# A change to a kernel

A Trainium2 kernel in raw Bass. Each change is traced through the code before it is run; then its result is given, and at the end why.

## The inputs

From the reference program:

~~~python
D_MODEL = 1024
BATCH = 1
SEQ = 512
DEPTH = 2
MIX_WIDTH = D_MODEL
GDN_HEADS = 4
GDN_DK = D_MODEL // 8
GDN_DV = D_MODEL // 8
GDN_CONV = 4
GDN_CHUNK = 64
GDN_QK = GDN_HEADS * GDN_DK
GDN_V = GDN_HEADS * GDN_DV
SC_WIDTH = D_MODEL // 4
SC_CONV = 3
DIFF_HEADS = 4
DIFF_DV = D_MODEL // 16
DIFF_DQK = DIFF_DV // 2
DIFF_QK = DIFF_HEADS * 2 * DIFF_DQK
DIFF_V = DIFF_HEADS * DIFF_DV
ATTN_BLOCK = 128
REL_BUCKETS = 32
REL_MAX_DIST = 128
PEER_HEADS = 8
PEER_KEYS = 128
PEER_EXPERTS = PEER_KEYS * PEER_KEYS
PEER_TOPK = 16
PEER_DKEY = D_MODEL // 4
PEER_BLOCK = 128
EPS = 1e-6
IN_SPLITS = (GDN_QK, GDN_QK, GDN_V, GDN_V, GDN_HEADS, GDN_HEADS,
             SC_WIDTH, SC_WIDTH, SC_WIDTH,
             DIFF_QK, DIFF_QK, DIFF_V)
IN_WIDTH = 2 * GDN_QK + 2 * GDN_V + 2 * GDN_HEADS + 3 * SC_WIDTH + 2 * DIFF_QK + DIFF_V
kernel_name = 'hybrid_gdn_shortconv_diffattn_peer'
_drawn_inputs = setup_inputs
def setup_inputs(seed: int = 0) -> dict:
    key = jax.random.key(seed)
    ks = jax.random.split(key, 20)
    f32 = jnp.float32
    def nrm(k, shape, scale):
        return jax.random.normal(k, shape, f32) * scale
    dt = jnp.exp(jax.random.uniform(ks[6], (DEPTH, GDN_HEADS), f32, math.log(1e-3), math.log(1e-1)))
    return {
        'x': nrm(ks[0], (BATCH, SEQ, D_MODEL), 1.0),
        'rel_bias': nrm(ks[1], (REL_BUCKETS, DIFF_HEADS), 0.5),
        'attn_norm': 1.0 + nrm(ks[2], (DEPTH, D_MODEL), 0.02),
        'w_in': nrm(ks[3], (DEPTH, D_MODEL, IN_WIDTH), D_MODEL ** -0.5),
        'gdn_conv': nrm(ks[4], (DEPTH, GDN_CONV, 2 * GDN_QK + GDN_V), GDN_CONV ** -0.5),
        'gdn_a_log': jnp.log(jax.random.uniform(ks[5], (DEPTH, GDN_HEADS), f32, 1.0, 16.0)),
        'gdn_dt_bias': dt + jnp.log(-jnp.expm1(-dt)),
        'gdn_out_norm': 1.0 + nrm(ks[7], (DEPTH, GDN_DV), 0.02),
        'sc_conv': nrm(ks[8], (DEPTH, SC_CONV, SC_WIDTH), SC_CONV ** -0.5),
        'diff_q_norm': 1.0 + nrm(ks[9], (DEPTH, DIFF_DQK), 0.02),
        'diff_k_norm': 1.0 + nrm(ks[10], (DEPTH, DIFF_DQK), 0.02),
        'diff_lambda': nrm(ks[11], (DEPTH, 4, DIFF_DQK), 0.1),
        'diff_subln': 1.0 + nrm(ks[12], (DEPTH, DIFF_DV), 0.02),
        'w_out': nrm(ks[13], (DEPTH, MIX_WIDTH, D_MODEL), MIX_WIDTH ** -0.5),
        'ffn_norm': 1.0 + nrm(ks[14], (DEPTH, D_MODEL), 0.02),
        'peer_wq': nrm(ks[15], (DEPTH, D_MODEL, PEER_HEADS * PEER_DKEY), D_MODEL ** -0.5),
        'peer_keys': nrm(ks[16], (DEPTH, PEER_HEADS, 2, PEER_KEYS, PEER_DKEY // 2), (PEER_DKEY // 2) ** -0.5),
        'peer_u': nrm(ks[17], (DEPTH, PEER_EXPERTS, D_MODEL), D_MODEL ** -0.5),
        'peer_v': nrm(ks[18], (DEPTH, PEER_EXPERTS, D_MODEL), 0.25),
    }
def setup_inputs(seed=0):
    import zlib
    import numpy as np
    out = dict(_drawn_inputs(seed))
    spreads = {}
    factors = {'gdn_out_norm': 3.085, 'diff_q_norm': 3.234, 'diff_k_norm': 3.213, 'diff_subln': 3.407}
    for name, (base, spread) in spreads.items():
        noise = np.random.default_rng([zlib.crc32(name.encode()), seed]).standard_normal(out[name].shape)
        drawn = base * np.exp(spread * noise) if base else spread * noise
        out[name] = jnp.asarray(drawn.astype(out[name].dtype))
    for name, factor in factors.items():
        out[name] = (out[name] * factor).astype(out[name].dtype)
    return out
~~~

## The kernel

This version passes the check below. Parts that the changes do not touch are left out, as marked.

~~~python
import math
from contextlib import ExitStack
import concourse.bass as bass
import numpy as np
from concourse import mybir
P = 128
D = 1024
SEQ = 512
DEPTH = 2
TILES = SEQ // P
PAIRS = DEPTH * TILES
KC = D // P
# ... lines 13 to 16 left out
IN_W = 3592
C_Z, C_B, C_A, C_SC, C_DQ, C_DV = 1536, 2048, 2052, 2056, 2824, 3336
BLK = IN_W // 8
BUCKETS = 32
# ... lines 21 to 23 left out
GW = 1024
STRIP = 896
# ... lines 26 to 33 left out
SLOTS = 16
LEVELS = 7
WSLOTS = 4
W_ITEMS = 28
PG, PA, P_CW, P_SW, P_ON, P_QG, P_SUB, P_NA, P_DT, P_LAM, P_OFF = 0, 1024, 1032, 1080, 1086, 1214, 1278, 1342, 1346, 1350, 1351
P_W = 1352
PROJ = {"solo": (["nT0", "nT1"] + [f"pj{b}" for b in range(4)], [f"pj{b}" for b in range(4, 8)]),
        "lead": (["nT0", "nT1", "kT0", "kT1"] + [f"{n}{b}" for b in range(4) for n in ("pj", "pk")], [f"{n}{b}" for b in range(4, 8) for n in ("pj", "pk")]),
        "follow": ([], [])}
MIXERS = (["sT0", "sT1", "gcum", "grow"]
          + ["cN0", "cN1", "cN2", "qhT", "khT", "kbT", "kk", "qk", "qgT", "X0"]
          + [f"{n}{m}" for m in range(1, LEVELS - 1) for n in ("X", "D", "DT")] + ["dT", "X6", "DT6"]
          + ["wT", "vn", "oo", "sn", "lg00", "lg01", "yT"]
          + [n for h in range(1, 4) for n in (f"lg{h}0", f"lg{h}1", f"aT{h-1}", f"pv{h-1}")] + ["aT3", "pv3", "zT"]
# ... lines 48 to 56 stand in the diff
    "follow": "n0:LUUUUUUV pj0:UUUU pj1:UUUU pj2:UUUU pj3:UUUU xT:UUV pj4:UU pj5:UUV pj6:UU pj7:UUV conv:UUV cN:UUV kbT:UUV "
              "X0:UUV L1:UUUV L2:UU L3:UUV L4:UU L5:UUV L6:UUU vn:UUUUUUU sn:UUUV y:GSH at1:CUUUU at2:UUUUUVV at3:UUUUUVV pv3:UUUUUVV op0:UUUUUUUUUV op1:UUUUUU nm:UU "
              "wq0:UUUUUUU wq1:UUUUUUU wq2:UUUUUUU wq3:UUUUUUUV " + SELECT,
    None: "end:L" + "UUUUUV" * 12 + "UUUUGUUUUSHUUUUC" + "UUUUV" * 14 + "GVVC" + "V" * NV}
def sequence(plan, first=False):
    out, row, n = [], 0, dict.fromkeys("ULHGCS", 0)
    n["V"] = EARLY
    for part in plan.split():
        where, kinds = part.split(":")
        for kind in kinds:
            if not (first and kind == "V" and n["V"] < NV):
                out.append((where, kind, n[kind], row))
                row += {"U": 1, "V": UNIT}.get(kind, 0)
            n[kind] += 1
    assert n["U"] == K and n["V"] in (2 * NV + EARLY, 3 * NV) and [n[k] for k in "LHGCS"] == [1, 1, 2, 2, 1] and row % SLOTS == 0
# ... lines 72 to 91 stand in the diff
          diff_k_norm, diff_lambda, diff_subln, w_out, ffn_norm, peer_wq, peer_keys, peer_u, peer_v,
          bucket_onehot, out, strip_scr, keys_scr, par_scr, proj_scr):
    f32, i32, u32 = mybir.dt.float32, mybir.dt.int32, mybir.dt.uint32
    ALU = mybir.AluOpType
# ... lines 96 to 98 left out
    with ctx:
# ... lines 100 to 103 left out
        hbuf = sb("hbuf", TILES * D)
        ring = sb("ring", SLOTS * D)
# ... lines 106 to 108 left out
        nT = sb("nT", D)
        n2A = sb("n2A", D)
        proj, projB = sb("proj", IN_W), sb("projB", IN_W)
# ... lines 112 to 129 left out
        ar = sb("arena", 5672)
        work = [ctx.enter_context(nc.psum_tensor(f"work{b}", [P, 512], f32)) for b in range(BANKS)]
        accs = ctx.enter_context(nc.psum_tensor("accs", [P, D], f32))
        n2U = ctx.enter_context(nc.psum_tensor("n2U", [P, D], f32))
        acc = [accs[:, 512 * c:512 * c + 512] for c in range(2)]
        idle = acc + [n2U[:, 512 * c:512 * c + 512] for c in range(2)]
        step_names = ["var_ready", "sd_ready", "h_copied", "ssq_ready",
# ... lines 137 to 141 left out
        late_names = ["dve_chain", "normed", "par_loaded", "keys_loaded", "gates_arg", "gates_exp", "gelu_ready", "coef_ready"]
# ... lines 143 to 148 left out
        S = Turn([{n: sem(f"{n}_{p}") for n in late_names} for p in range(2)], {n: sem(n) for n in step_names})
        full = Turn([[sem(f"bank_full{b}_{p}") for b in range(BANKS)] for p in range(2)])
        free = Turn([[sem(f"bank_free{b}_{p}") for b in range(BANKS)] for p in range(2)])
        TURN = {"solo": 0, "lead": 0, "follow": 1, None: 0}
# ... lines 153 to 157 left out
        row_in = [sem(f"row{r}") for r in range(SLOTS)]
        usedU, usedV, idx_ready, idxR_ready, blocks_ready = sem("usedU"), sem("usedV"), sem("idx_ready"), sem("idxR_ready"), sem("blocks_ready")
        wrow = [sem(f"weights{i}") for i in range(WSLOTS)]
# ... lines 161 to 166 left out
        pro_strip, pro_gain, pro_taps, pro_rest = sem("pro_strip"), sem("pro_gain"), sem("pro_taps"), sem("pro_rest")
# ... lines 168 to 177 left out
        conv_x, conv_y, sT, xs, tapv = ar[:, 0:1572], ar[:, 1572:3108], ar[:, 3108:3876], ar[:, 3876:4136], ar[:, 4136:5672]
        sq, kb, qhT, khT, kbT, qgT = ar[:, 0:1024], ar[:, 1024:1536], ar[:, 1536:2048], ar[:, 2048:2560], ar[:, 2560:3072], ar[:, 3072:3584]
        et, lt, xm, mxa = ar[:, 3584:4096], ar[:, 4096:4608], ar[:, 4608:5120], ar[:, 5120:5632]
        mxb, tm = ar[:, 0:512], ar[:, 512:1024]
        ttm = proj[:, 0:512]
        gbc, nwT, vnew, osb = proj[:, 0:512], kbT, xm, mxa
        qn, kn, vb = proj[:, 0:512], proj[:, 512:1024], proj[:, 1024:1536]
        nTk = ar[:, 3108:4132]
# ... lines 186 to 192 stand in the diff
        ssq, var, sd, rstd = small[:, 0:16], small[:, 16:32], small[:, 32:48], small[:, 48:64]
        beta, xa, g, ga1, ga2 = small[:, 64:68], small[:, 68:72], small[:, 72:76], small[:, 76:80], small[:, 80:84]
        gc, gl, eg, egl, ed, gdif = small[:, 84:88], small[:, 88:92], small[:, 92:96], small[:, 96:100], small[:, 100:104], small[:, 104:108]
        lmax, lneg, lsum, lrec = small[:, 108:116], small[:, 116:124], small[:, 124:132], small[:, 132:140]
        lcoef, ccur, gsum = small[:, 140:144], small[:, 144:145], small[:, 146:154]
        grec, coff = small[:, 154:162], small[:, 162:163]
        w_in_d = w_in.rearrange("l (k p) n -> l p k n", p=P)
        w_out_d = w_out.rearrange("l (k p) n -> l p k n", p=P)
        wq_d = peer_wq.rearrange("l (k p) n -> l p k n", p=P)
        uT = peer_u.rearrange("l e d -> (l e) d")
        vT = peer_v.rearrange("l e d -> (l e) d")
        def wslot(i, n):
            s = (i % WSLOTS) * 2048
# ... lines 206 to 212 stand in the diff
            step(PAIRS, None, True)
        def items_before(t, mode):
            if mode == "solo":
                return W_ITEMS * t
            both = 2 * W_ITEMS - FIRST_ITEM["follow"]
            return both // 2 * (t - int(mode == "follow")) + (2 * W_ITEMS - both) + (W_ITEMS if mode == "follow" else 0)
        mode = ["solo"]
        def raw():
            return projB if mode[0] == "follow" else proj
        def par_of(l):
            return (par[:], par1)[l]
        def order(a, first):
            return ORDER["first" if first else a]
# ... lines 226 to 233 left out
        def row_count(t, row, first):
            return 16 * (row // SLOTS + 1 + (0 if first else 2 * K // SLOTS * (t - 1) - UNIT * (NV - EARLY) // SLOTS))
# ... lines 236 to 239 left out
        def _(sp):
            h3, x3 = hbuf[:].rearrange("p (t d) -> p t d", t=TILES), x[0].rearrange("(t p) d -> p t d", p=P)
# ... lines 242 to 245 left out
            def tables():
# ... lines 247 to 250 left out
                for h in range(4):
                    src = strip_scr[h].rearrange("p n -> (p n)")[127:127 + P * (GW - 1)].rearrange("(p n) -> p n", n=GW - 1)[:, 0:STRIP]
                    sp.dma_start(strip[:, h * STRIP:(h + 1) * STRIP], src).then_inc(pro_strip, 16)
                sp.wait_ge(pro_done, 1)
                sp.wait_ge(pro_ffn, 32)
                sp.dma_start(par_scr[1], par1).then_inc(pro_scr, 16)
                sp.wait_ge(pro_keyT, 8)
# ... lines 258 to 264 stand in the diff
                    if first and i == 20:
# ... lines 266 to 273 stand in the diff
                        src, n, half, b = wq_d, 512, i % 2, (i - 20) // 2
# ... lines 275 to 281 stand in the diff
            out_d = out[0].rearrange("(t p) d -> p t d", p=P)
            sp.wait_ge(out_ready, 1)
            sp.dma_start(out_d[:, 0:TILES - 1], h3[:, 0:TILES - 1]).then_inc(out_done, 16)
            sp.wait_ge(out_ready, 2)
            sp.dma_start(out_d[:, TILES - 1:TILES], h3[:, TILES - 1:TILES]).then_inc(out_done, 16)
            sp.wait_ge(out_done, 32)
        @block.gpsimd
        def _(pool):
# ... lines 290 to 309 left out
            for l in range(DEPTH):
                if l:
                    pool.dma_start(par_of(l)[:, PA:PA + KC], attn_norm[l].rearrange("(k p) -> p k", p=P), allow_slow_non_contiguous=True).then_inc(pro_misc, 16)
                for d, src in ((P_ON, gdn_out_norm[l]), (P_QG, diff_q_norm[l]), (P_QG + 32, diff_k_norm[l]), (P_SUB, diff_subln[l]),
                               (P_NA, gdn_a_log[l]), (P_DT, gdn_dt_bias[l])):
                    w = src.shape[0]
                    pool.dma_start(par_of(l)[:, d:d + w], src.partition_broadcast(P)).then_inc(pro_misc, 16)
# ... lines 317 to 321 left out
            for l in range(DEPTH):
                pool.dma_start(par_of(l)[:, PG:PG + D], ffn_norm[l].partition_broadcast(P)).then_inc(pro_ffn, 16)
            def slot_free(t, first, row, before, seen):
                if row >= SLOTS:
                    tt, (kind, n) = t, before[row - SLOTS]
                elif first:
                    return
                else:
                    tt, (kind, n) = t - 1, LAST[row]
                if seen.get((kind, row < SLOTS), -1) >= n:
                    return
                seen[kind, row < SLOTS] = n
                if kind == "U":
# ... lines 335 to 338 left out
            def gather(table, idx, row):
                s = row % SLOTS
                nc.gpsimd.indirect_dma_start(ring[:, s * D:(s + 1) * D], None, table, bass.IndirectOffsetOnAxis(ap=idx, axis=0)).then_inc(row_in[s], 16)
            def step(t, a, gathered, first=False):
                if not gathered:
                    return
                before, seen = rows_of(order(a, first)), {}
                for _, kind, n, row in order(a, first):
                    if kind == "U":
                        if n % HALF == 0:
                            pool.wait_ge(idx_ready, 2 * t - 1 + n // HALF)
                            pool.sem_inc(drained_tick, 1)
                        slot_free(t, first, row, before, seen)
                        gather(uT, idxU[:, n:n + 1], row)
                    if kind == "V":
                        if n == EARLY or n % NV == 0:
                            pool.wait_ge(idxR_ready, 2 * (t - 1) + n // NV)
                            pool.sem_inc(drained_tick, 1)
                        for r in range(UNIT):
                            slot_free(t, first, row + r, before, seen)
                            kk = UNIT * unit_of(n) + r
                            gather(vT, idxR[:, kk:kk + 1], row + r)
            schedule(pool, step)
        @block.scalar
        def _(act):
            now = [0]
            def filled(name):
                b, o = BANK[mode[0]][name]
                if name in PRODUCTS[mode[0]]:
                    act.wait_ge(w_used, items_before(now[0], mode[0]) + PRODUCTS[mode[0]][name] - FIRST_ITEM[mode[0]] + 2)
                else:
                    act.wait_ge(full[b], FULL[mode[0]][name])
                return work[b]
            def empty(name, dst, cols, scale=None, src=None):
                w = filled(name)
                s = w[:, 0:cols] if src is None else src(w)
                kw = {} if scale is None else {"scale": scale}
                nc.scalar.activation(dst, s, ACT.Copy, **kw).then_inc(free[BANK[mode[0]][name][0]], 1)
            def got(name, dst):
                empty(name, dst, 512)
            def got_normed(name, dst, i):
                w = filled(name)
                for k in range(4):
                    ins = nc.scalar.activation(dst[:, P * k:P * k + P], w[:, P * k:P * k + P], ACT.Copy, scale=par[:, PA + 4 * i + k:PA + 4 * i + k + 1])
                ins.then_inc(free[BANK[mode[0]][name][0]], 1)
            roots = [0]
            def root(n):
                roots[0] += 1
                act.wait_ge(S["var_ready"], roots[0])
                nc.scalar.activation(sd[:, 0:n], var[:, 0:n], ACT.Sqrt).then_inc(S["sd_ready"], 1)
# ... lines 389 to 392 left out
                    act.wait_ge(S["coef_ready"], q // NV)
                for r in range(UNIT):
                    d, kk = UNIT * (q % WBUFS) + r, UNIT * unit_of(q) + r
                    nc.scalar.activation(wv[:, d * QUARTER:(d + 1) * QUARTER], stack[:], ACT.Copy, scale=coefR[:, kk:kk + 1]).then_inc(blocks_ready, 1)
# ... lines 397 to 407 stand in the diff
                    root(1)
                mix("n1")
                if lead:
                    act.wait_ge(S["h_copied"], 2)
                    nc.scalar.activation(proj[:, 2048:3072], n2A[:], ACT.Square, accum_out=ssq[:, 0:1]).then_inc(S["ssq_ready"], 1)
                    root(1)
                if not follow:
                    for i in range(2):
                        got_normed(f"nT{i}", nT[:, 512 * i:512 * i + 512], i)
                if lead:
                    for i in range(2):
                        got_normed(f"kT{i}", nTk[:, 512 * i:512 * i + 512], i)
                def proj_out(b):
                    mix(f"pj{b}")
                    if follow:
                        return
                    empty(f"pj{b}", proj[:, b * BLK:(b + 1) * BLK], BLK)
                    if lead:
                        empty(f"pk{b}", projB[:, b * BLK:(b + 1) * BLK], BLK)
                for b in range(4):
                    proj_out(b)
                for i in range(3):
                    empty(f"xT{i}", v3(conv_x, 12, 131)[:, 4 * i:4 * i + 4, 3:131], 512, src=lambda w: v3(w[:], 4, P))
                mix("xT")
# ... lines 432 to 444 left out
                empty("sT1", sT[:, 512:768], 256)
                mix("conv")
                empty("gcum", small[:, 84:92], 8)
# ... lines 448 to 453 left out
                for i in range(3):
                    got(f"cN{i}", proj[:, 512 * i:512 * i + 512])
                mix("cN")
                root(8)
                mix("kbT")
                got("qhT", qhT)
                got("khT", khT)
                got("kbT", kbT)
                got("qgT", qgT)
                mix("X0")
                for m in range(1, LEVELS):
                    mix(f"L{m}")
                    if m == 3:
                        root(16)
                    if m == LEVELS - 1:
# ... lines 469 to 472 left out
                        nc.scalar.activation(kdst, v3(w[:, 256:512], 2, P), ACT.Copy).then_inc(free[BANK[mode[0]]["dT"][0]], 1)
                        nc.scalar.activation(vcache[:, bass.ds(jj * 256, 256)], raw()[:, C_DV:C_DV + 256], ACT.Copy).then_inc(S["kv_stored"], 1)
                    got(f"X{m}", xm)
                empty("wT", nwT, 512, scale=-1.0)
                got("vn", vnew)
                got("oo", osb)
                mix("vn")
                mix("sn")
                root(4)
# ... lines 482 to 487 left out
                got("yT", nT[:, 0:512])
                mix("y")
                for h in range(4):
                    for m in range(2):
                        act.wait_ge(S["lg_ready"], 2 * h + m + 1)
                        o = ((h % 2) * 2 + m) * 512
                        nc.scalar.activation(lgs[:, o:o + 512], lgs[:, o:o + 512], ACT.Exp, bias=lneg[:, 2 * h + m:2 * h + m + 1],
                                             accum_out=lsum[:, 2 * h + m:2 * h + m + 1]).then_inc(S["exp_ready"], 1)
                    if h:
                        mix(f"at{h}")
                        got(f"aT{h-1}", aTs[:, 512 * ((h - 1) % 2):512 * ((h - 1) % 2) + 512])
                        empty(f"pv{h-1}", od[:, 64 * (h - 1):64 * h], 64)
                got("aT3", aTs[:, 512:1024])
                empty("pv3", od[:, 192:256], 64)
                mix("pv3")
                root(4)
                empty("zT", nT[:, 768:1024], 256)
# ... lines 505 to 508 left out
                    act.wait_ge(pro_scr, 16 * 7)
                act.dma_start(keysT, keys_scr[bass.ds(layer(j), 1)].rearrange("o p n -> p (o n)")).then_inc(S["keys_loaded"], 16)
                mix("nm")
                act.wait_ge(S["h_copied"], {"solo": 2, "lead": 3, "follow": 1}[mode[0]])
                nc.scalar.activation(junk, n2A[:], ACT.Square, accum_out=ssq[:, 0:1]).then_inc(S["ssq_ready"], 1)
# ... lines 514 to 519 stand in the diff
                    for s in stale()[i::4]:
                        act.sem_clear(s)
                for i in range(4):
                    got(f"qT{i}", qTp[:, 512 * i:512 * i + 512])
# ... lines 524 to 546 stand in the diff
                act.sem_inc(met, 1)
            def exps():
                act.wait_ge(pro_misc, 16 * 17)
                for l in range(DEPTH):
# ... lines 551 to 563 left out
            def prepare(name):
                if name == "pj2":
                    exps()
                if name == "conv":
                    strips_out()
                if name in ("at1", "at2"):
# ... lines 570 to 573 left out
            def step(t, a, gathered, first=False):
                mode[0] = a
                turn(a, first)
                def mix(name):
                    if not gathered:
                        prepare(name)
                    for where, kind, n, _ in order(a, first):
                        if gathered and where == name and kind == "V":
                            blocks_to(t, first, n)
# ... lines 583 to 590 stand in the diff
        @block.tensor
        def _(pe):
            def fill(name):
                b, o = BANK[mode[0]][name]
# ... lines 595 to 597 left out
            def filled(name, ins):
                ins.then_inc(full[BANK[mode[0]][name][0]], 1)
            def out_of(name):
                b, o = BANK[mode[0]][name]
                pe.wait_ge(free[b], o)
            def flip(name, blocks, cols=P):
                w = fill(name)
                for i, s in enumerate(blocks):
                    ins = nc.tensor.transpose(w[:, i * P:(i + 1) * P], s, ident[:])
                filled(name, ins)
            def blocks(ap, n):
                return [ap[:, i * P:(i + 1) * P] for i in range(n)]
# ... lines 610 to 614 left out
            def rows_v(t, first, q, row):
# ... lines 616 to 618 left out
                for r in range(UNIT):
                    pe.wait_ge(row_in[(row + r) % SLOTS], row_count(t, row + r, first))
                for c in range(2):
                    for r in range(UNIT):
                        d, s = UNIT * (q % WBUFS) + r, (row + r) % SLOTS
                        ins = nc.tensor.matmul(acc[c][quarter(r), :], wv[:, d * QUARTER:(d + 1) * QUARTER], ring[:, s * D + 512 * c:s * D + 512 * c + 512],
                                               start=(unit_of(q) == 0), stop=(unit_of(q) == 2 * NV - 1))
                ins.then_inc(usedV, 1)
            def product(j, names, i0, n):
                for name, left in zip(names, (nT, nTk)):
                    w = fill(name)
                    for half in range(2):
                        i = i0 + half
                        pe.wait_ge(wrow[i % WSLOTS], 16 // WSLOTS * items_before(j, mode[0]) + 16 * ((i - FIRST_ITEM[mode[0]]) // WSLOTS + 1))
                        for k in range(4):
                            kc = 4 * half + k
                            ins = nc.tensor.matmul(w[:, 0:n], left[:, kc * P:(kc + 1) * P], wslot(i, n)[:, k, :], start=(kc == 0), stop=(kc == 7))
                        if name == names[-1]:
                            ins.then_inc(w_used, 1)
                    if name != names[-1]:
                        filled(name, ins)
            def stage_a(j, mix):
                mix("n0")
                mix("n1")
                lead, follow = mode[0] == "lead", mode[0] == "follow"
                if not follow:
                    pe.wait_ge(S["normed"], 1)
                    for i in range(2):
                        flip(f"nT{i}", blocks(proj[:, 512 * i:512 * i + 512], 4))
                if lead:
                    pe.wait_ge(S["normed"], 2)
                    for i in range(2):
                        flip(f"kT{i}", blocks(n2A[:, 512 * i:512 * i + 512], 4))
                for n in {"solo": ("nT0", "nT1"), "lead": ("nT0", "nT1", "kT0", "kT1"), "follow": ()}[mode[0]]:
                    out_of(n)
                for b in range(8):
                    if not follow:
                        product(j, (f"pj{b}", f"pk{b}") if lead else (f"pj{b}",), 2 * b, BLK)
                    mix(f"pj{b}")
                    if b == 3:
                        if not follow:
                            for i in range(4):
                                out_of(f"pj{i}")
                        for i in range(3):
                            flip(f"xT{i}", blocks(raw()[:, 512 * i:512 * i + 512], 4))
                        mix("xT")
                if not follow:
                    for b in range(4, 8):
                        out_of(f"pj{b}")
                flip("sT0", blocks(raw()[:, C_SC:C_SC + 512], 4))
                flip("sT1", blocks(raw()[:, C_SC + 512:C_SC + 768], 2))
                mix("conv")
# ... lines 671 to 677 left out
                for i in range(3):
                    flip(f"cN{i}", blocks(conv_y[:, 512 * i:512 * i + 512], 4))
                mix("cN")
                pe.wait_ge(S["qk_scaled"], 1)
                flip("qhT", blocks(qn, 4))
                flip("khT", blocks(kn, 4))
                pe.wait_ge(S["kb_ready"], 1)
                flip("kbT", blocks(kb, 4))
                mix("kbT")
                for n in ("qhT", "khT", "kbT"):
                    out_of(n)
                heads("kk", [(khT[:, h * P:(h + 1) * P], kbT[:, h * P:(h + 1) * P]) for h in range(GH)])
                heads("qk", [(khT[:, h * P:(h + 1) * P], qhT[:, h * P:(h + 1) * P]) for h in range(GH)])
                pe.wait_ge(S["qg_ready"], 1)
                flip("qgT", blocks(qn, 4))
                pe.wait_ge(S["mx_ready"], 1)
                heads("X0", [(mxa[:, h * P:(h + 1) * P], ident[:]) for h in range(GH)])
                mix("X0")
                for m in range(1, LEVELS):
                    mx = (mxa, mxb)[m % 2]
                    if m == LEVELS - 1:
                        pe.wait_ge(S["dqk_ready"], 1)
                        flip("dT", blocks(raw()[:, C_DQ:C_DQ + 512], 4))
                    pe.wait_ge(S["mx_ready"], m + 1)
                    out_of(f"D{m-1}" if m > 1 else "X0")
                    heads(f"X{m}", [(mx[:, h * P:(h + 1) * P], tm[:, h * P:(h + 1) * P]) for h in range(GH)])
                    mix(f"L{m}")
                    out_of(f"X{m}")
                    if m == 1:
                        pe.wait_ge(S["TT_ready"], 1)
                    else:
                        out_of(f"DT{m-1}")
                    if m < LEVELS - 1:
                        heads(f"D{m}", [(ttm[:, h * P:(h + 1) * P], xm[:, h * P:(h + 1) * P]) for h in range(GH)])
                    heads(f"DT{m}", [(xm[:, h * P:(h + 1) * P], ttm[:, h * P:(h + 1) * P]) for h in range(GH)])
                out_of(f"DT{LEVELS-1}")
                pe.wait_ge(S["kd_ready"], 1)
                heads("wT", [(kb[:, h * P:(h + 1) * P], ttm[:, h * P:(h + 1) * P]) for h in range(GH)])
                out_of("wT")
                out_of("qgT")
                w = fill("vn")
# ... lines 719 to 722 left out
                filled("vn", ins)
                mix("vn")
                out_of("vn")
# ... lines 726 to 732 left out
                heads("sn", [(kn[:, h * P:(h + 1) * P], vnew[:, h * P:(h + 1) * P]) for h in range(GH)])
                mix("sn")
                out_of("dT")
# ... lines 736 to 742 left out
                def values(h):
                    pe.wait_ge(S["attn_ready"], h + 1)
                    lg = lgs[:, (h % 2) * 1024:(h % 2) * 1024 + 512]
                    flip(f"aT{h}", blocks(lg, 4))
                    out_of(f"aT{h}")
# ... lines 748 to 754 left out
                flip("yT", blocks(osb, 4))
# ... lines 756 to 761 left out
                mix("pv3")
                pe.wait_ge(S["yd_ready"], 1)
                flip("zT", blocks(od, 2))
                out_of("yT")
                out_of("zT")
                pe.wait_ge(S["ysc_ready"], 1)
                for i in range(2):
                    product(j, (f"op{i}",), 16 + 2 * i, 512)
                    mix(f"op{i}")
                mix("nm")
                pe.wait_ge(S["normed"], {"solo": 2, "lead": 3, "follow": 1}[mode[0]])
                for i in range(2):
                    flip(f"mT{i}", blocks(n2A[:, 512 * i:512 * i + 512], 4))
                for i in range(2):
                    out_of(f"mT{i}")
                for i in range(4):
                    product(j, (f"wq{i}",), 20 + 2 * i, 512)
                    mix(f"wq{i}")
                for i in range(4):
                    out_of(f"wq{i}")
                    flip(f"qT{i}", blocks(proj[:, 512 * i:512 * i + 512], 4))
                out_of("qT3")
                pe.wait_ge(S["keys_loaded"], 16)
                for i in range(4):
# ... lines 786 to 791 stand in the diff
                pe.wait_ge(pro_misc, 16 * 17)
                for b in range(12):
                    nc.tensor.transpose(accs[:, b * 8:(b + 1) * 8], taps[0:8, b * P:(b + 1) * P], ident[0:8, 0:8])
                for b in range(2):
# ... lines 796 to 817 left out
            def prepare(name):
                if name == "pj2":
                    tap_columns()
                if name == "conv":
                    bias_strips()
                if name in ("at1", "at2"):
# ... lines 824 to 828 left out
            def step(t, a, gathered, first=False):
                mode[0] = a
                turn(a, first)
                def mix(name):
                    if not gathered:
                        prepare(name)
                    for where, kind, n, row in order(a, first):
                        if gathered and where == name and kind == "V":
                            rows_v(t, first, n, row)
                if not a:
                    mix("end")
                    return
                stage_a(t, mix)
                pe.drain().then_inc(pe_end, 1)
                pe.wait_ge(step_go, t + 2)
                pe.sem_inc(met, 1)
            schedule(pe, step)
        @block.vector
        def _(dve):
# ... lines 848 to 855 left out
            def filled(name, j=None):
                b, o = BANK[mode[0]][name]
                if name in PRODUCTS[mode[0]]:
                    dve.wait_ge(w_used, items_before(j, mode[0]) + PRODUCTS[mode[0]][name] - FIRST_ITEM[mode[0]] + 2)
                else:
                    dve.wait_ge(full[b], FULL[mode[0]][name])
                return work[b], (free[b], o)
            def emptied(name):
                b, o = BANK[mode[0]][name]
                dve.wait_ge(free[b], o)
            roots = [0]
            def root(n, width):
                V.tensor_scalar(var[:, 0:n], ssq[:, 0:n], 1.0 / width, EPS, ALU.mult, ALU.add).then_inc(S["var_ready"], 1)
                roots[0] += 1
                dve.wait_ge(S["sd_ready"], roots[0])
                link(V.reciprocal(rstd[:, 0:n], sd[:, 0:n]))
            def squares(tmp, ap, n, w):
                link(V.tensor_tensor(tmp, ap, ap, ALU.mult))
                link(V.tensor_reduce(ssq[:, 0:n], v3(tmp, n, w), AX, ALU.add))
            def dot(t, first, kk, row):
                s = row % SLOTS
                dve.wait_ge(row_in[s], row_count(t, row, first))
                rw = ring[:, s * D:(s + 1) * D]
                V.tensor_tensor_reduce(out=rw, in0=rw, in1=n2U[:], scale=1.0, scalar=0.0, op0=ALU.mult, op1=ALU.add,
                                       accum_out=hid[:, kk:kk + 1]).then_inc(usedU, 1)
            def top16(n, w, src, vals, inds, mix, r):
                for part in range(2):
                    o = 8 * part
                    for i in range(n):
                        ins = V.max(out=vals[:, 16 * i + o:16 * i + o + 8], in_=src[:, w * i:w * i + w])
                    link(ins)
                    mix(f"r{r + 3 * part}")
                    for i in range(n):
                        ins = V.max_index(out=inds[:, 16 * i + o:16 * i + o + 8], in_max=vals[:, 16 * i + o:16 * i + o + 8], in_values=src[:, w * i:w * i + w])
# ... lines 890 to 892 left out
                    if part == 0:
                        for i in range(n):
                            ins = V.match_replace(out=src[:, w * i:w * i + w], in_to_replace=vals[:, 16 * i:16 * i + 8],
                                                  in_values=src[:, w * i:w * i + w], imm_value=-3e38)
                        link(ins)
                        mix(f"r{r + 2}")
            def stage_a(j, mix, u, first):
                jj = j % TILES
                lead, follow = mode[0] == "lead", mode[0] == "follow"
                if not follow:
                    link(V.tensor_copy(proj[:, 0:1024], cut(hbuf, D, jj)), "h_copied")
# ... lines 904 to 908 left out
                if not follow:
                    dve.wait_ge(S["ssq_ready"], 1)
                    root(1, D)
                    V.tensor_scalar(proj[:, 0:1024], proj[:, 0:1024], rstd[:, 0:1], None, ALU.mult).then_inc(S["normed"], 1)
                if lead:
                    link(V.tensor_copy(n2A[:], cut(hbuf, D, (j + 1) % TILES)), "h_copied")
                    dve.wait_ge(S["ssq_ready"], 2)
                    root(1, D)
                    V.tensor_scalar(n2A[:], n2A[:], rstd[:, 0:1], None, ALU.mult).then_inc(S["normed"], 1)
# ... lines 918 to 965 left out
                mix("cN")
                emptied("cN0")
                emptied("cN1")
                qk = proj[:, 0:1024]
                squares(sq, qk, 8, P)
                root(8, 1.0)
                link(V.tensor_scalar(rstd[:, 0:4], rstd[:, 0:4], P ** -0.5, None, ALU.mult))
                link(V.tensor_tensor(v3(qk, 8, P), v3(qk, 8, P), rep(rstd[:, 0:8], 2, P), ALU.mult), "qk_scaled")
# ... lines 974 to 977 left out
                mix("kbT")
# ... lines 979 to 981 left out
                filled("kbT")
# ... lines 983 to 995 left out
                mix("X0")
                w, fr = filled("X0")
# ... lines 998 to 1001 left out
                for m in range(1, LEVELS):
# ... lines 1003 to 1007 left out
                    if m == 3:
                        root(16, 32)
                        link(V.tensor_tensor(v3(dqk, 16, 32), v3(dqk, 16, 32), rep(rstd[:, 0:16], 2, 32), ALU.mult))
                        d4 = dqk.rearrange("p (a b c) -> p a b c", a=2, b=8)
                        link(V.tensor_tensor(d4, d4, rep(v3(par[:, P_QG:P_QG + 64], 2, 32), 2, 8), ALU.mult), "dqk_ready")
                    if m < LEVELS - 1:
                        w, fr = filled(f"D{m}")
# ... lines 1015 to 1017 left out
                mix("vn")
                w, fr = filled("sn")
# ... lines 1020 to 1022 left out
                mix("sn")
                emptied("oo")
                squares(dsq, osb, 4, P)
                root(4, P)
                link(V.tensor_tensor(v3(osb, 4, P), v3(osb, 4, P), rep(rstd[:, 0:4], 2, P), ALU.mult))
# ... lines 1028 to 1031 left out
                def logits(h):
# ... lines 1033 to 1035 left out
                    for m in range(2):
# ... lines 1037 to 1039 left out
                        link(V.tensor_tensor_reduce(out=lgs[:, o:o + 512], in0=w[:], in1=win[:, 512 * h:512 * h + 512], scale=1.0, scalar=-3e38,
                                                    op0=ALU.add, op1=ALU.max, accum_out=lmax[:, i:i + 1]), fr)
# ... lines 1042 to 1056 left out
                mix("pv3")
# ... lines 1058 to 1060 left out
                root(4, 64)
                link(V.tensor_tensor(v3(od, 4, 64), v3(od, 4, 64), rep(rstd[:, 0:4], 2, 64), ALU.mult))
                link(V.tensor_tensor(v3(od, 4, 64), v3(od, 4, 64), rep(par[:, P_SUB:P_SUB + 64], 1, 4), ALU.mult), "yd_ready")
                for i in range(2):
                    mix(f"op{i}")
                    w, fr = filled(f"op{i}", j)
                    hh = hbuf[:, bass.ds(jj * D + 512 * i, 512)]
                    link(V.tensor_tensor(hh, hh, w[:], ALU.add), fr)
                link(V.tensor_copy(n2A[:], cut(hbuf, D, jj)), "h_copied")
                mix("nm")
                dve.wait_ge(S["ssq_ready"], {"solo": 2, "lead": 3, "follow": 1}[mode[0]])
# ... lines 1072 to 1077 stand in the diff
                for c in range(2):
                    select(c, mix)
            def select(c, mix):
                def part(ap, n):
# ... lines 1082 to 1087 left out
                top16(8, P, part(scores, 1024), tv, part(topi, 128), mix, o)
# ... lines 1089 to 1101 left out
                for half, e in ((0, ea), (1, eb)):
                    if half == 0:
# ... lines 1104 to 1108 left out
                    link(V.tensor_tensor(o4, o4, rep(i4[:, :, half, :], 2, TOPK), ALU.mult))
                    link(V.tensor_reduce(e, v3(oh, HALF, TOPK), AX, ALU.add))
                    mix(f"r{o + 8 + half}")
# ... lines 1112 to 1118 left out
            def sums_in(t, q):
                dve.wait_ge(usedV, units_v(t, q))
                hh = cut(hbuf, D, (t - 2) % TILES if q == NV else TILES - 1)
# ... lines 1122 to 1140 left out
            def step(t, a, gathered, first=False):
                mode[0] = a
                turn(a, first)
                count.clear()
                roots[0] = 0
                def mix(name):
                    if not gathered and name == "n1":
                        prepare()
                    if not gathered and name == "nm":
                        dve.wait_ge(pro_ffn, 32)
                        dve.wait_ge(pro_rest, 16)
                    for where, kind, n, row in order(a, first):
                        if not gathered or where != name:
                            continue
                        if kind == "U":
                            dot(t, first, n, row)
                        if kind == "L":
                            rows_by_quarter(0)
                        if kind == "S" and not first:
                            sums_in(t, NV)
                        if kind == "H":
                            rows_by_quarter(1)
                        if kind == "C":
                            coefs(n)
                        if kind == "S" and not a:
                            dve.sem_inc(out_ready, 1)
                if not a:
                    mix("end")
                    sums_in(t, 3 * NV)
                    dve.sem_inc(out_ready, 1)
                    return
                stage_a(t, mix, gathered, first)
                link(V.tensor_copy(n2U[:], n2A[:]))
                meet(t)
# ... lines 1175 to 1227 left out
def _bucket_onehot():
    half = BUCKETS // 2
# ... lines 1230 to 1257 left out
~~~

## The check

Each version is built for the chip and then run in the instruction-level simulator with its race detector on. The run must end, and the outputs must be finite and agree with the reference within bounds. A version can fail by a data race, a semaphore race, a deadlock, NaN or inf, wrong values, a read of memory that it has not written, or a refusal by the build. The simulator fills memory that was never written with NaN and refuses most reads of bytes that still belong to an earlier tile.

## Change 1, to the kernel above

~~~diff
--- before.py
+++ after.py
@@ -48,9 +48,9 @@
           + ["op0", "op1", "mT0", "mT1"] + [f"wq{i}" for i in range(4)] + [f"qT{i}" for i in range(4)] + [f"sc{i}" for i in range(4)])
 SELECT = "sc:G r0:V r1:V r2:CV r3:V r5:V r9:V r11:V r13:V r15:V r17:V r20:V r21:V"
 PLAN = {
-    "solo": "n0:LVVVVVVVVVVVV n1:UUU pj0:UUUUUU pj1:UUUUUU pj2:UUUUUU pj3:UUUUUU xT:U pj4:UUUU pj5:UUUU pj6:UUUU pj7:UUUUUUUUU conv:U cN:U kbT:U X0:U "
-            "L1:UUU L2:UU L3:UU L4:UU L5:UU L6:G vn:CS sn:HV y:V at1:UUUUUV at2:UUUUUV at3:UUUUUV pv3:UUUUUV op0:UUUUUUUUU op1:UUUUUU nm:U "
-            "wq0:UUUUUUU wq1:UUUUUUUV wq2:UUUUUUU wq3:UUUUUUUV " + SELECT,
+    "first": "n0:LVVVVVVVVVVVVUUUUUU pj0:UUUU pj1:UUUU pj2:UUUU pj3:UUUU xT:UUU pj4:UUU pj5:UUU pj6:UUU pj7:UUU conv:UUU cN:UUU kbT:UUU X0:UUU "
+            "L1:UUUU L2:UUUU L3:UUUU L4:UUUU L5:UUUG L6:CSUU vn:UU sn:UVV y:V at1:UUUUUV at2:UUUUUV at3:UUUUUV pv3:UUUUUV op0:UUUUUUUUH op1:UUUUUV nm:UU "
+            "wq0:UUUUU wq1:UUUUU wq2:UUUUU wq3:UUUUU " + SELECT,
     "lead": "n0:L n1:UUUUUUUU pj0:UUUUUUU pj1:UUUUUUUV pj2:UUUUUUU pj3:UUUUUUUV xT:U pj4:UUUU pj5:UUUUV pj6:UUUUV pj7:UUUUUUUUU conv:V "
             "cN:UV kbT:UV X0:V L1:UUUV L2:UV L3:UV L4:UGV L5:U L6:UUS vn:UUUUUC sn:HV y:V at1:UUUUUV at2:UUUUUV at3:UUUUUV pv3:UUUUU op0:UUUUUUUU op1:UUUUUV nm:U "
             "wq0:UUUUUU wq1:UUUUUV wq2:UUUUU wq3:UUUUV " + SELECT,
@@ -72,20 +72,20 @@
     return out
 def rows_of(seq):
     return [(kind, n) for _, kind, n, _ in seq for _ in range({"U": 1, "V": UNIT}.get(kind, 0))]
-ORDER = {**{m: sequence(PLAN[m]) for m in PLAN}, "first": sequence(PLAN["solo"], True)}
-LAST = rows_of(ORDER["solo"])[-SLOTS:]
-assert all(rows_of(ORDER[m])[-SLOTS:] == LAST for m in ("first", "lead", "follow"))
+ORDER = {**{m: sequence(PLAN[m]) for m in PLAN}, "first": sequence(PLAN["first"], True), "solo": []}
+LAST = rows_of(ORDER["first"])[-SLOTS:]
+assert all(rows_of(ORDER[m])[-SLOTS:] == LAST for m in ("lead", "follow"))
 QUARTER = P // UNIT
 WBUFS = 4
 AHEAD = 2
 BANKS = 4
 TAIL_PRODUCTS = {**{f"op{b}": 16 + 2 * b for b in range(2)}, **{f"wq{b}": 20 + 2 * b for b in range(4)}}
-PRODUCTS = {"solo": {**{f"pj{b}": 2 * b for b in range(8)}, **TAIL_PRODUCTS}, "lead": {**{f"pk{b}": 2 * b for b in range(8)}, **TAIL_PRODUCTS},
+PRODUCTS = {"solo": {**{f"pj{b}": 2 * b for b in range(8)}, **TAIL_PRODUCTS, **{f"pk{b}": W_ITEMS + 2 * b for b in range(8)}}, "lead": {**{f"pk{b}": 2 * b for b in range(8)}, **TAIL_PRODUCTS},
             "follow": TAIL_PRODUCTS}
 FIRST_ITEM = {"solo": 0, "lead": 0, "follow": 16}
 BANK, FULL = {}, {}
 for _mode, (_a, _b) in PROJ.items():
-    _g = _a + ["xT0", "xT1", "xT2"] + _b + MIXERS
+    _g = _a + ["xT0", "xT1", "xT2"] + _b + MIXERS + (["kT0", "kT1"] + [f"pk{b}" for b in range(8)] if _mode == "solo" else [])
     BANK[_mode] = {n: (i % BANKS, i // BANKS + 1) for i, n in enumerate(_g)}
     FULL[_mode] = {n: sum(i % BANKS == k % BANKS and m not in PRODUCTS[_mode] for k, m in enumerate(_g[:i + 1])) for i, n in enumerate(_g)}
 def build(nc, x, rel_bias, attn_norm, w_in, gdn_conv, gdn_a_log, gdn_dt_bias, gdn_out_norm, sc_conv, diff_q_norm,
@@ -186,7 +186,7 @@
         win, lgs, aTs, qTa, dsq = ar[:, 0:2048], ar[:, 2048:4096], ar[:, 4096:5120], n2A[:, 0:256], n2A[:, 256:768]
         od, odsq = proj[:, 0:256], proj[:, 256:512]
         keysT, qTp, cand, onehot, junk = ar[:, 0:2048], ar[:, 2048:4096], ar[:, 0:2048], ar[:, 2048:4096], ar[:, 4096:5120]
-        scores = proj[:, 0:2048]
+        scores, second = proj[:, 0:2048], ar[:, 4096:5120]
         topv, topi, topf = proj[:, 2048:2304], proj[:, 2304:2560].bitcast(u32), proj[:, 2560:2816]
         best, pos, posx = proj[:, 2816:2944], proj[:, 2944:3072].bitcast(u32), proj[:, 3072:3200].bitcast(u32)
         posf, e0, e1 = proj[:, 3200:3328], proj[:, 3328:3456], proj[:, 3456:3584]
@@ -206,7 +206,7 @@
             return wring[:, s:s + 4 * n].rearrange("p (k n) -> p k n", k=4)
         def schedule(eng, step):
             step(0, "solo", False)
-            step(1, "solo", True, True)
+            step(1, "follow", True, True)
             with eng.Fori(2, PAIRS - 1, 2) as t:
                 step(t, "lead", True)
                 step(t + 1, "follow", True)
@@ -258,7 +258,7 @@
                 for l in range(DEPTH):
                     sp.dma_start(keys_scr[l], keys_out[:, 2048 * l:2048 * l + 2048]).then_inc(pro_scr, 16)
             def weights(j, mode, first=False):
-                for i in range(FIRST_ITEM[mode], W_ITEMS):
+                for i in range(FIRST_ITEM[mode], W_ITEMS + (16 if mode == "solo" else 0)):
                     if first and i == 16:
                         sp.dma_start(v3(keys_in, 32, P), peer_keys.rearrange("l h p n d -> n (l h p) d")).then_inc(pro_key, 16)
                         sp.dma_start(h3[:, 1:TILES], x3[:, 1:TILES]).then_inc(pro_rest, 16)
@@ -266,8 +266,8 @@
                         tables()
                     if not (first and i < WSLOTS):
                         sp.wait_ge(w_used, items_before(j, mode) + (i - FIRST_ITEM[mode] - WSLOTS + 1))
-                    if i < 16:
-                        src, n, half, b = w_in_d, BLK, i % 2, i // 2
+                    if i < 16 or i >= W_ITEMS:
+                        src, n, half, b = w_in_d, BLK, i % 2, i % W_ITEMS // 2
                     elif i < 20:
                         src, n, half, b = w_out_d, 512, i % 2, (i - 16) // 2
                     else:
@@ -275,7 +275,7 @@
                     sp.dma_start(wslot(i, n), src[bass.ds(layer(j), 1), :, 4 * half:4 * half + 4, n * b:n * b + n].rearrange("o p k n -> p (o k) n")
                                  ).then_inc(wrow[i % WSLOTS], 16)
             weights(0, "solo", True)
-            weights(1, "solo")
+            weights(1, "follow")
             with sp.Fori(2, PAIRS - 1, 2) as j:
                 weights(j, "lead")
                 weights(j + 1, "follow")
@@ -397,11 +397,11 @@
             def blocks_to(t, first, q):
                 for i in range(q if q % NV == 0 else q + AHEAD, min(q + AHEAD, q // NV * NV + NV - 1) + 1):
                     coef_blocks(t, first, i)
-            def stage_a(j, mix, u):
+            def stage_a(j, mix, u, first):
                 now[0] = j
                 roots[0] = 0
                 mix("n0")
-                lead, follow = mode[0] == "lead", mode[0] == "follow"
+                lead, follow, solo = mode[0] == "lead", mode[0] == "follow", mode[0] == "solo"
                 if not follow:
                     act.wait_ge(S["h_copied"], 1)
                     nc.scalar.activation(proj[:, 1024:2048], proj[:, 0:1024], ACT.Square, accum_out=ssq[:, 0:1]).then_inc(S["ssq_ready"], 1)
@@ -514,6 +514,11 @@
                 root(1)
                 for i in range(2):
                     got(f"mT{i}", nT[:, 512 * i:512 * i + 512])
+                if solo:
+                    act.wait_ge(pro_rest, 16)
+                    nc.scalar.activation(projB[:, 0:D], hbuf[:, D:2 * D], ACT.Square, accum_out=ssq[:, 0:1]).then_inc(S["ssq_ready"], 1)
+                    root(1)
+                    act.wait_ge(S["normed"], 3)
                 for i in range(4):
                     mix(f"wq{i}")
                     got(f"wq{i}", proj[:, 512 * i:512 * i + 512])
@@ -524,23 +529,32 @@
                 for i in range(4):
                     got(f"sc{i}", scores[:, 512 * i:512 * i + 512])
                 mix("sc")
-                if follow:
+                def second_out(blocks):
+                    for b in blocks:
+                        if solo:
+                            empty(f"pk{b}", projB[:, b * BLK:(b + 1) * BLK], BLK)
+                if solo:
+                    for i in range(2):
+                        got_normed(f"kT{i}", nT[:, 512 * i:512 * i + 512], i)
+                if follow and not first:
                     act.wait_ge(S["normed"], 1)
                     act.dma_start(par[:], par_scr[1:2].rearrange("o p n -> p (o n)")).then_inc(S["par_loaded"], 16)
                 for c in range(2):
                     for i in range(8):
                         mix(f"r{11 * c + i}")
+                    second_out(range(4 * c, 4 * c + 3))
                     act.wait_ge(S["gates_arg"], c + 1)
                     b = best[:, HALF * c:HALF * c + HALF]
                     nc.scalar.activation(b, b, ACT.Exp).then_inc(S["gates_exp"], 1)
                     for i in range(8, 11):
                         mix(f"r{11 * c + i}")
+                    second_out(range(4 * c + 3, 4 * c + 4))
             def gelu(t, c):
                 act.wait_ge(usedU, K * (t - 1) + HALF * (c + 1))
                 h = hid[:, HALF * c:HALF * c + HALF]
                 nc.scalar.activation(h, h, ACT.Gelu).then_inc(S["gelu_ready"], 1)
-            def finish(t, a):
-                if a == "follow":
+            def finish(t, a, first):
+                if a == "follow" and not first:
                     act.wait_ge(S["par_loaded"], 16)
                 act.drain().then_inc(act_end, 1)
                 act.wait_ge(step_go, t + 1)
@@ -583,8 +597,8 @@
                         if gathered and where == name and kind == "G":
                             gelu(t, n)
                 if a:
-                    stage_a(t, mix, gathered)
-                    finish(t + 1, a)
+                    stage_a(t, mix, gathered, first)
+                    finish(t + 1, a, first)
                 else:
                     mix("end")
             schedule(act, step)
@@ -786,6 +800,14 @@
                     out_of(f"qT{i}")
                     heads(f"sc{i}", [(qTp[:, 512 * i + a * P:512 * i + (a + 1) * P], keysT[:, 512 * i + a * P:512 * i + (a + 1) * P]) for a in range(4)])
                 mix("sc")
+                if mode[0] == "solo":
+                    pe.wait_ge(S["normed"], 3)
+                    for i in range(2):
+                        flip(f"kT{i}", blocks(second[:, 512 * i:512 * i + 512], 4))
+                    for i in range(2):
+                        out_of(f"kT{i}")
+                    for b in range(8):
+                        product(j, (f"pk{b}",), W_ITEMS + 2 * b, BLK)
                 for i in range(22):
                     mix(f"r{i}")
             def tap_columns():
@@ -1072,6 +1094,10 @@
                 root(1, D)
                 link(V.scalar_tensor_tensor(out=n2A[:], in0=n2A[:], scalar=rstd[:, 0:1], in1=par[:, PG:PG + D],
                                             op0=ALU.mult, op1=ALU.mult), "normed")
+                if mode[0] == "solo":
+                    dve.wait_ge(S["ssq_ready"], 3)
+                    root(1, D)
+                    V.tensor_scalar(second, hbuf[:, D:2 * D], rstd[:, 0:1], None, ALU.mult).then_inc(S["normed"], 1)
                 for i in range(4):
                     mix(f"wq{i}")
                 mix("sc")
~~~

### Trace

1. Hunks, in order.
 - `PLAN`: the "solo" plan becomes a "first" plan with other places for U, V, G, C, S, H.
 - `ORDER`, `LAST`: "solo" is now `[]`; "first" is its own sequence.
 - `PRODUCTS`, `BANK`, `FULL`: solo gains `kT0`, `kT1`, `pk0..7` at the end of its list.
 - `second = ar[:, 4096:5120]`, a new alias in the arena.
 - `schedule`: step 1 becomes "follow".
 - `weights`: solo loads 16 more items into `wring`; step 1 loads the follow items.
 - ACT: Square of `hbuf[:, D:2*D]` into `projB`, `root(1)`, a wait on `normed` 3, `kT` copies into `nT`, `pk` copies into `projB`; the `par` reload is skipped when first.
 - PE: flips `second`, then eight `pk` products.
 - DVE: normalises tile 1 into `second`.

2. Plan counts. U in "first": n0 6, pj0-3 16 (22), xT 25, pj4-7 37, conv, cN, kbT, X0 to 49, L1-L4 65, L5 68, L6 70, vn 72, sn 73, at1-pv3 93, op0 101, op1 106, nm 108, wq 128. That is K, which `K * (t - 1) + HALF * (c + 1)` and the top-16 of 8 heads put at 128. V: 12 + 2 + 1 + 4 + 1 + 12 = 32. `QUARTER = P // UNIT` is used with four quarters, so UNIT is 4, NV 16, and EARLY 4 (the None plan has 44 V, ending at 48 = 3·NV). Here V ends at 36 = 2·NV+EARLY. The first 12, n 4 to 15, are skipped. Rows: 128 + 20·4 = 208 = 13·16, so the row assertion holds. `row_count` at t=2 starts from 16 − 3 = 13 rounds per slot, which agrees. The last 16 rows are V 32..35 in "first", "lead" and "follow", so the `LAST` assertion holds.

3. Does G, C or H come too early? G 0 needs 64 dots; 65 are issued by L4 and G stands at L5. C 0 is at L6, before V 16 at sn, whose blocks wait `coef_ready` 1. H is at op0; the first V that needs the second half is n=32, at r15. G 1 at sc follows all 128 dots, and C 1 at r2 precedes V 32. S is ignored on DVE when first. The bodies of `coefs` and `rows_by_quarter` are left out, so a scratch overlap at L6 or op0 cannot be checked; nothing printed shows one.

4. Can the ring lock up? V16 takes rows 73-76, V17 77-80, V18 81-84, at1's U 85-89. Row 89 needs row 73, which PE frees at sn, before at1. At2's U are 94-98 and need rows 78-82: V17 at sn and V18 at y. Op1's U are 129-133 and need up to 117, V22 at pv3. Wq2's first rows, 150-153, need 134-137, V23 at op1. Every dependence points to an earlier place, and ACT's `blocks_to` builds each unit at or before that place. The two V at sn ask for blocks 16-18 and then 19, which fit in WBUFS = 4. No cycle appears.

5. Weight counts. Solo now uses 28 + 16 = 44 items. `items_before(1, "follow")` is 20·0 + 16 + 28 = 44, and lead at t=2 is 20·2 + 16 = 56 = 44 + 12. Follow at t=3 is 40 + 16 + 28 = 84 = 56 + 28. For `wrow`, 4·44 = 176 = 11 loads per slot, and 44 and 16 are both multiples of 4, so slots keep their phase. Item 28 waits 16·(28//4+1) = 128, the eighth load of slot 0. The last, 43, waits 176. SP's refill of item 43 waits `w_used` ≥ 40, the release of item 39 in that slot. Column block `i % W_ITEMS // 2` runs 0 to 7, and `half` is `i % 2` with an even base.

6. The bank bookkeeping. New solo names are appended, so earlier banks keep their numbers. `pk` products increment `w_used` only, and `PRODUCTS["solo"]` excludes them from `FULL`; ACT waits `28 + 2b + 2`, the second half of item pair b. `kT` goes through `flip`, which increments `full`. ACT empties kT0, kT1, pk0..7 in that order, so each `free` count is met in order. ACT between them waits `gates_arg`, which DVE raises without PE's `pk` work: no loop.

7. Is the second norm ordered on `ssq`, `var`, `sd`, `rstd`? ACT's second Square writes `ssq[:, 0:1]` after its own `root(1)`, which waited `var_ready`; that increment completes DVE's read of `ssq`. DVE waits `ssq_ready` 3 and then writes `var`, after `sd_ready` showed ACT had read it. The new `reciprocal` overwrites `rstd` after DVE's wait on `sd_ready`, which follows ACT's wait on the new `var_ready`, raised behind the `scalar_tensor_tensor` that read it. Both engines add one root at the same place, so `roots` agree.

8. The `sem_clear` loop. In the wq loop ACT runs `for s in stale()[i::4]: act.sem_clear(s)`. Names outside `late_names` have no second copy, so `sd_ready` and `ssq_ready` may be among those cleared. Could DVE still be waiting on them? `act.wait_ge(S["normed"], 3)` sits before that loop, and `normed` 3 comes after DVE has passed `ssq_ready` 3 and `sd_ready`. `normed` itself is a late name. That line closes it.

9. Buffers. `second` shares bytes with `junk` and `aTs`. `junk` was finished when ssq_ready 2 was met; `aTs` was consumed by `pv3` long before. `keysT`, `qTp`, `cand` and `onehot` end at 4096, so select leaves `second` alone while PE reads it. `nT`: ACT writes kT after `got("wq3")` waited on `w_used`, so PE has finished reading the mT contents; `pk` waits `out_of` both kT. `product` pairs the single name with `nT`, which is right. `projB` takes a Square dump and then all eight blocks, 8·449 = 3592 columns, complete. Solo's `raw()` is `proj`, so no reader is disturbed. If a prologue buffer shares `projB`, its definition is left out; the `pro_scr` 16·7 wait stands ahead on ACT.

10. The source of tile 1. SP writes `h3[:, 1:TILES]` with `pro_rest`; ACT waits it explicitly and DVE waits it at "nm" in the ungathered step. No sum or `op` add touches tile 1 before step 1. The scale is `par` columns `PA`, layer 0, correct for tokens 128 to 255. Operands of the new Square and of DVE's `tensor_scalar` are SBUF, and so are the [P,1] scalars: legal.

11. Follow at step 1. Its waits are `normed` 1, `ssq_ready` 1, `h_copied` 1, all met by its own nm stage. It must not reload layer 1's `par` since steps 2 and 3 are layer 0; `follow and not first` skips both the DMA and the `par_loaded` wait. `TURN` gives follow 1 after solo's 0. The body of `turn(a, first)` is left out, so how `first` modifies that is unseen. The step end drains ACT after `pk7`, so `projB` is complete before step 1 reads it.

12. Weighing. No fault was found. The riskiest new accesses are the second root beside the clears, closed by `act.wait_ge(S["normed"], 3)`, and `nT` reuse, closed by the `w_used` wait. Residual doubt lies in `turn` and in scratch used by `coefs` and `rows_by_quarter` at their new places. The forecast is a pass.

Verdict before the run: it passes the check (chance of passing: 80 in 100).

### Result

The version passed the check. It also gave the right result on a Trainium2 chip.

## Why change 1 passed

A near version failed with a semaphore race:

~~~text
SemaphoreRace: Activation (I-5852) clears semaphore 117:sd_ready from 7 to 0 but is not ordered after these increments of it, which may then land after it:
  Activation (I-5834) (incremented it to 7)
~~~

From that version to this one:

~~~diff
--- before.py
+++ after.py
@@ -519,4 +519,5 @@
                     nc.scalar.activation(projB[:, 0:D], hbuf[:, D:2 * D], ACT.Square, accum_out=ssq[:, 0:1]).then_inc(S["ssq_ready"], 1)
                     root(1)
+                    act.wait_ge(S["normed"], 3)
                 for i in range(4):
                     mix(f"wq{i}")
~~~

The place that the near version broke is ACT's added `root(1)` in the solo step, shortly before the wq loop runs `act.sem_clear(s)` over `stale()`. By count, the solo roots before it are six: one at n1, `root(8)`, `root(16)`, `root(4)` twice, and `root(1)` at nm. The added Sqrt therefore raises `sd_ready` to 7, the value in the message.

ACT issues both that increment and the clear, but the message states the rule: program order on the engine does not show that the increment has landed before the clear. The near version had no wait tied to it before the clear. `got("wq0")` waits on `w_used`, and PE's wq products do not depend on the second norm. The message names I-5852 as the clear, and by that count I-5834 is the added Sqrt.

`act.wait_ge(S["normed"], 3)` closes the gap. DVE raises `normed` a third time only after `dve.wait_ge(S["sd_ready"], roots[0])` has passed with 7, so the increment has landed. The sixth root was already protected through `normed` 2: PE waits for it before the mT flips, and ACT waits for those through `got`. The message faults only the near version; no chip run of that version is shown.

The trace in hindsight. The forecast was right. Step 8 decided it: it found the clear loop, named `sd_ready`, and closed it with `act.wait_ge(S["normed"], 3)`. It asked "Could DVE still be waiting on them?", while the message names ACT's own increment still in flight; the same chain through DVE's wait closes both. The recount agrees: 128 U, 32 V, 208 rows, 44 items and waits of 128 and 176. 

Steps 3, 9 and 11 left open `coefs`, `rows_by_quarter`, the prologue buffers and `turn`, whose lines are left out. The pass and the correct chip result show no failure there in those runs; they do not show the unseen lines.

To carry over. When a change adds a compute instruction's semaphore increment ahead of a clear on the same engine, check that this engine first has a wait that shows the increment has landed (here, a wait for something that follows another engine's wait for it) or an explicit drain.
